# A change to a kernel

A Trainium2 kernel in raw Bass. Each change is traced through the code before it is run; then its result is given, and at the end why.

## The inputs

From the reference program:

~~~python
D_MODEL = 1024
BATCH = 1
SEQ = 512
DEPTH = 2
N_A_LAYERS = DEPTH // 2
N_B_LAYERS = DEPTH - N_A_LAYERS
HEAD_DIM = 64
MIX_WIDTH = D_MODEL
MEM_HEADS = 4
MEM_WIDTH = MEM_HEADS * HEAD_DIM
MAIN_WIDTH = MIX_WIDTH - MEM_WIDTH
CHUNK = 128
A_GROUPS = 6
A_GROUP_DIM = MAIN_WIDTH // A_GROUPS
FOX_HEADS = MAIN_WIDTH // HEAD_DIM
Q_BLOCK = 128
N_MEM = 256
D_FF = -(-8 * D_MODEL // (3 * 256)) * 256
RMS_EPS = 1e-6
LN_EPS = 1e-5
FORGET_BIAS = 4.0
DEPTH_2 = 1
GRID_W = 64
CTX_LEN = 256
RWKV_WIDTH = 512
RWKV_HEAD = 64
RWKV_HEADS = RWKV_WIDTH // RWKV_HEAD
DECAY_LORA = 32
AAA_LORA = 32
GATE_LORA = 96
DIFF_WIDTH = D_MODEL - RWKV_WIDTH
DIFF_HEAD = 64
DIFF_HEADS = DIFF_WIDTH // (2 * DIFF_HEAD)
D_FF_2 = 2816
CONV_W = 3
ROPE_THETA = 10000.0
NORM_EPS = 1e-6
LN_X_EPS = 64e-5
SUBLN_EPS = 1e-5
ATTN_SCALE = DIFF_HEAD ** -0.5
RWKV_COLS = 3 * RWKV_WIDTH + DECAY_LORA + AAA_LORA + GATE_LORA
DIFF_QK = DIFF_HEADS * 2 * DIFF_HEAD
DIFF_V = DIFF_HEADS * 2 * DIFF_HEAD
def setup_inputs(seed=0):
    out = dict(first_inputs(seed))
    for name, value in second_inputs(seed + 1).items():
        if name != "x":
            out[name + "_2"] = value
    return out
def setup_inputs(seed=0):
    import zlib
    import numpy as np
    out = dict(_drawn_inputs(seed))
    spreads = {}
    factors = {'ln_mem': 5.145,
     'ln_v_b': 5.96,
     'b_forget': 28.248,
     'b_mod_2': 3.492,
     'g_pre_mix_2': 6.924,
     'g_post_mix_2': 8.0,
     'g_pre_ffn_2': 5.818,
     'g_post_ffn_2': 8.0,
     'w2_fwd_2': 43.373,
     'a0_fwd_2': 8.0,
     'a2_fwd_2': 5.32,
     'w2_bwd_2': 41.506,
     'a0_bwd_2': 8.0,
     'a2_bwd_2': 5.351,
     'k_a_2': 2.724,
     'r_k_2': 3.559,
     'ln_x_w_2': 200.0,
     'ln_x_b_2': 200.0,
     'lam_q1_2': 8.0,
     'lam_k1_2': 8.0,
     'lam_q2_2': 39.027,
     'lam_k2_2': 8.0,
     'subln_w_2': 200.0,
     'ffn_conv_b_2': 8.0,
     'ln_shared': 5.384,
     'c_ctx_2': 2.803,
     'w0_fwd_2': 6.923,
     'w0_bwd_2': 6.378,
     'k_k_2': 44.321}
    for name, (base, spread) in spreads.items():
        noise = np.random.default_rng([zlib.crc32(name.encode()), seed]).standard_normal(out[name].shape)
        drawn = base * np.exp(spread * noise) if base else spread * noise
        out[name] = jnp.asarray(drawn.astype(out[name].dtype))
    for name, factor in factors.items():
        out[name] = (out[name] * factor).astype(out[name].dtype)
    return out
~~~

## The kernel

This version passes the check below. Parts that the changes do not touch are left out, as marked.

~~~python
from contextlib import ExitStack
import numpy as np
import concourse.bass as bass
from concourse import mybir
F32 = mybir.dt.float32
ALU = mybir.AluOpType
ACT = mybir.ActivationFunctionType
AX_X = mybir.AxisListType.X
P = 128
D = 1024
KD = D // P
S = 512
NM = 256
NC_CTX = 256
D_FF = 2816
KF = D_FF // P
# ... lines 17 to 22 left out
SLOTS = 4
# ... lines 24 to 28 left out
O_VEC = O_CTX + KD * NC_CTX
# ... lines 30 to 50 left out
        self.eng, self.sem, self.count, self.per, self.i, self.k = eng, sem, 0, 0, None, 0
    def link(self, ins):
        ins.then_inc(self.sem, 1)
        if self.i is None:
            self.count += 1
            self.eng.wait_ge(self.sem, self.count)
        else:
            self.k += 1
            self.eng.wait_ge(self.sem, self.i * self.per + (self.count + self.k))
    def enter(self, i, per):
        self.i, self.per, self.k = i, per, 0
    def leave(self, trips):
        assert self.k == self.per, (self.k, self.per)
        self.count += trips * self.per
        self.i = None
class Stream:
    def __init__(self, k, eng):
        self.k, self.eng, self.n, self.i, self.per = k, eng, 0, None, 0
    def enter(self, i, per):
        assert per % SLOTS == 0
        self.i, self.per, self.start = i, per, self.n
    def leave(self, trips):
        assert self.n - self.start == self.per
        self.n = self.start + trips * self.per
        self.i = None
    def load(self, src, kc, cols):
        n, e = self.n, self.eng
        if n >= SLOTS:
            need = 2 * (n - SLOTS + 1)
            e.wait_ge(self.k.half_done, need if self.i is None else self.i * (2 * self.per) + need)
        e.dma_start(self.k.slot(n % SLOTS, kc, cols), src).then_inc(self.k.tile_landed[n % SLOTS], 16)
        self.n += 1
    def take(self, kc, cols):
        n = self.n
        need = 16 * (n // SLOTS + 1)
        if self.i is not None:
            need = self.i * (16 * (self.per // SLOTS)) + need
        self.eng.wait_ge(self.k.tile_landed[n % SLOTS], need)
        self.n += 1
        return self.k.slot(n % SLOTS, kc, cols)
class Kit:
    pass
def view(M, off, *dims):
    n = int(np.prod(dims))
    v = M[:, off:off + n]
    if len(dims) == 1:
        return v
    names = "abcde"[:len(dims)]
    return v.rearrange("p (" + " ".join(names) + ") -> p " + " ".join(names),
                       **{c: d for c, d in zip(names[1:], dims[1:])})
# ... lines 101 to 108 left out
    M = k.M
# ... lines 110 to 122 left out
    M, a = k.M, k.a
# ... lines 124 to 131 left out
    for n, (t, r, cnt, c0, width, src) in enumerate(k.row_sources.values()):
# ... lines 133 to 138 left out
    for n, (blocks, _) in enumerate(turns(k)):
# ... lines 140 to 150 left out
    for n, (_, dst) in enumerate(turns(k)):
# ... lines 152 to 157 left out
        self.src, self.n, self.outs = src, n, outs
        self.sq = view(k.M, scratch, 2, n)
        self.acc = view(k.M, scratch + 2 * n, n)
        self.rstd = view(k.M, scratch + 3 * n, n)
        self.tmp = view(k.M, scratch + 4 * n, 2, n)
        self.before, k.outs = k.outs, k.outs + KD * len(outs)
        self.nth, k.norms = k.norms, k.norms + 1
        self.pth = k.posts
        s = k.norm_sems
        self.squared, self.added, self.summed, self.inverted, self.rooted, self.scaled, self.moved, self.renewed, self.normed = (
            s[x] for x in NORM_SIGNALS)
# ... lines 169 to 183 left out
def norm_tensor(k, pe, j, bank):
    if j.chained:
        for c in range(KD):
            pe.wait_ge(j.squared, KD * j.nth + c + 1)
            pe.matmul(bank[:, :j.n], k.means, j.sq[:, c % 2, :], start=c == 0, stop=c == KD - 1).then_inc(j.added, 1)
        return
    pe.wait_ge(j.added, KD * (j.nth + 1))
    pe.matmul(bank[:, :j.n], k.means, j.acc, start=True, stop=True).then_inc(j.summed, 1)
# ... lines 192 to 203 left out
    for gain, dst, shift in j.outs:
# ... lines 205 to 217 left out
        ins = dve.scalar_tensor_tensor(out=j.tmp[:, c % 2, :], in0=j.src[:, c, :], scalar=gain(c), in1=j.rstd,
                                       op0=ALU.mult, op1=ALU.mult)
# ... lines 220 to 228 left out
class Phase:
    soft = False
    def __init__(self, name, sync=None, tensor=None, vector=None, scalar=None, pool=None):
        self.name, self.sync, self.tensor, self.vector, self.scalar, self.pool = name, sync, tensor, vector, scalar, pool
def block_feature(pe, bank, w, c0, m, rhs, kc, k0=0, start=True, stop=True):
    for q in range(kc):
        mm = pe.matmul(bank, w[:, q, c0:c0 + m], rhs(k0 + q), start=start and q == 0, stop=stop and q == kc - 1)
    return mm
def settle(k, pe, phase):
    for other, s in k.phase_end.items():
        if other != "tensor":
            pe.wait_ge(s, k.phase_index[phase] + 1)
class Lead:
    def __init__(self, phase, norm):
        self.phase, self.norm = phase.name, norm
        phase.soft = True
    def block(self, k, pe, bank, w, rhs):
        for q in range(KD):
            pe.wait_ge(self.norm.normed, self.norm.before + q + 1)
            mm = pe.matmul(bank, w[:, q, 0:P], rhs(q), start=q == 0, stop=q == KD - 1)
        mm.then_inc(k.half_done, 1)
        settle(k, pe, self.phase)
def block_token(pe, bank, act_chunk, w, kc):
    for q in range(kc):
        mm = pe.matmul(bank, act_chunk(q), w[:, q, :], start=q == 0, stop=q == kc - 1)
    return mm
def build(nc, a, out, stop=None, consts=None):
    k = Kit()
    k.a = a
    with ExitStack() as ctx:
        k.M = ctx.enter_context(nc.sbuf_tensor("sbuf", [P, WORDS], F32))
        k.psum = ctx.enter_context(nc.psum_tensor("psum", [P, 8 * 512], F32))
        k.bank = [k.psum[:, 512 * i:512 * (i + 1)] for i in range(8)]
        names = []
        def sem(name):
            names.append(name)
            return ctx.enter_context(nc.semaphore(name))
        k.sem = sem
        M = k.M
# ... lines 268 to 270 left out
        k.lower = M[:, O_CST + 3 * P:O_CST + 4 * P]
        k.H = view(M, O_H, KD, S)
        k.memT = view(M, O_MEM, KD, NM)
        k.ctxT = view(M, O_CTX, KD, NC_CTX)
        k.slot = lambda n, kc, cols: view(M, O_RING + n * SLOT_WORDS, kc, cols)
        k.const_in, k.tok_in, k.rows_in, k.rows_clear = sem("const_in"), sem("tok_in"), sem("rows_in"), sem("rows_clear")
        k.turned, k.turn_read, k.out_sent, k.half_done = sem("turned"), sem("turn_read"), sem("out_sent"), sem("half_done")
        k.dve_steps, k.act_steps, k.pool_steps = sem("dve_steps"), sem("act_steps"), sem("pool_steps")
# ... lines 279 to 284 stand in the diff
            r = 0
            for name, n in rows:
                w = P
                if name in a:
                    h = a[name]
                    src = h.rearrange(" ".join("abcd"[:len(h.shape)]) + " -> (" + " ".join("abcd"[:len(h.shape)]) + ")") if len(h.shape) > 1 else h
                    src = src.rearrange("(c p) -> c p", p=P)
                elif name.startswith("rwkv_tap"):
                    src = a["rwkv_conv_2"][0, int(name[-1]), 0:12 * P].rearrange("(c p) -> c p", p=P)
                elif name.startswith("ffn_tap"):
                    src = a["ffn_conv_2"][0, int(name[-1])].rearrange("(c p) -> c p", p=P)
                elif name == "rwkv_wl_taps":
                    src, w = a["rwkv_conv_2"][0, :, 1536:1568], 32
                    k.row_sources["rwkv_al_taps"] = (t, r, n, 64, 32, a["rwkv_conv_2"][0, :, 1568:1600])
                else:
                    src, w = a["rwkv_conv_2"][0, :, 1600:1696], 96
# ... lines 301 to 309 left out
        block = ctx.enter_context(nc.Block())
        def boundary(eng, me, n):
            eng.drain().then_inc(k.phase_end[me], 1)
            for other, s in k.phase_end.items():
                if other != me and not (me == "tensor" and phases[n].soft):
                    eng.wait_ge(s, n + 1)
        @block.sync
        def _(sp):
# ... lines 318 to 322 left out
        def _(pe):
# ... lines 324 to 329 left out
        def _(dve):
# ... lines 331 to 336 left out
        def _(act):
# ... lines 338 to 343 left out
        def _(pool):
# ... lines 345 to 349 left out
A_A = O_ARENA
A_B = A_A + KD * S
A_MIX = A_B + KD * S
A_Y = A_MIX + KD * S
A_HID = A_Y + KD * S
A_SCR = A_HID + KF * S
A_TMP = A_SCR + 6 * S
assert A_TMP + 4 * S <= WORDS
A_MN = A_HID
A_KM = A_MN + KD * NM
A_VM = A_KM + 2 * NM
A_QM = A_VM + 2 * NM
A_V = A_QM + 2 * S
# ... lines 363 to 370 left out
def norm_phase(k, name, jobs, post=None):
# ... lines 372 to 391 left out
    return Phase(name, tensor=tensor, scalar=scalar, vector=vector, pool=pool)
def square_scalar(k, act, j, copied, c, i=None):
    act.wait_ge(copied[0], at(i, 2, copied[1] + c + 1))
    act.wait_ge(j.added, at(i, 2, KD * j.nth + c - 1))
    src = j.src[:, bass.ds(at(i, 2, c), 1), :].rearrange("p a b -> p (a b)") if i is not None else j.src[:, c, :]
    act.activation(j.sq[:, c % 2, :], src, ACT.Square).then_inc(j.squared, 1)
def square_vector(k, dve, j, c, i=None):
    dve.wait_ge(j.squared, at(i, 2, KD * j.nth + c + 1))
    dve.wait_ge(j.added, at(i, 2, KD * j.nth + c))
    dve.tensor_tensor(j.acc, j.acc, j.sq[:, c % 2, :], ALU.add).then_inc(j.added, 1)
def make_norm(k, name, src, n, outs, scratch, after=None):
    j = Norm(k, name, src, n, outs, scratch)
    if not outs:
        k.posts += 1
    j.chained = after is not None
    if j.chained:
        j.src_post = after.pth
    else:
        j.sth, k.sums = k.sums, k.sums + 1
    return j
def mem_projection(k, L):
    t0 = k.plan
# ... lines 414 to 442 left out
    return Phase(phase.name, sync=sync, tensor=steps, vector=vector, scalar=phase.scalar, pool=phase.pool)
# ... lines 444 to 447 left out
    t0 = k.plan
    k.plan += 7
    M = k.M
    A, U, V, QM = view(M, A_A, KD, S), view(M, A_B, 6, S), view(M, A_V, 4, MAIN), view(M, A_QM, 2, S)
# ... lines 452 to 462 left out
        for h, half in enumerate(halves):
# ... lines 464 to 486 left out
        for h, half in enumerate(halves):
# ... lines 488 to 501 left out
    M = k.M
# ... lines 503 to 535 left out
    M = k.M
# ... lines 537 to 562 left out
    M = k.M
# ... lines 564 to 567 left out
    scored, maxed, raised, summed_inv, ready, turned, copied, valued, taken = (
        k.sem(f"{s.name}_{x}") for x in ("scored", "maxed", "raised", "inv", "ready", "turned", "copied", "valued", "taken"))
# ... lines 570 to 624 left out
    def take(dve, h):
        dve.wait_ge(valued, h + 1)
        dve.tensor_copy(s.out(h), k.bank[5 + h % 2][rows(h), :]).then_inc(taken, 1)
# ... lines 628 to 645 left out
    return Phase(s.name, tensor=tensor, vector=vector, scalar=scalar)
def mem_attention(k, L):
    M = k.M
# ... lines 649 to 657 left out
    M = k.M
# ... lines 659 to 667 left out
def input_projection_b(k, lead):
    t0 = k.plan
    k.plan += 11
    M = k.M
    A, B = view(M, A_A, KD, S), view(M, A_B, KD, S)
# ... lines 673 to 683 left out
    def tensor(k, pe):
        for h, half in enumerate(halves):
# ... lines 686 to 690 left out
            X = B if half[0] in "kvf" else A
# ... lines 692 to 705 left out
    def scalar(k, act):
        for h, half in enumerate(halves):
            act.wait_ge(k.half_done, 2 * t0 + h + 1)
            bank = k.bank[h % 4][:, :]
            if half[0] == "v":
                _, c, t = half
# ... lines 712 to 719 left out
            else:
                dst = {"k": K, "q": Q, "m": QM}[half[0]][:, half[1], :]
# ... lines 722 to 728 left out
        self.w, self.first = w, first
# ... lines 730 to 732 left out
def forget_phase(k):
    M = k.M
    Z = view(M, A_NEGC, S)
    E, R = view(M, A_SCR, S), view(M, A_SCR + S, S)
# ... lines 737 to 747 left out
    def scalar(k, act):
        act.wait_ge(a, 1)
        k.act.link(act.activation(E[0:12, :], E[0:12, :], ACT.Exp, scale=-1.0))
        act.activation(E[0:12, :], E[0:12, :], ACT.Ln, bias=1.0).then_inc(b, 1)
    return Phase("forget", vector=vector, scalar=scalar)
def output_projection(k, name, w, post):
    t0 = k.plan
    k.plan += 4
    MIX, Y = view(k.M, A_MIX, KD, S), view(k.M, A_Y, KD, S)
    read = k.sem(f"{name}_read")
# ... lines 758 to 760 left out
    def tensor(k, pe):
        for b in range(KD):
            if b % 2 == 0:
                wt = k.pe_stream.take(KD, 256)
            if b >= 4:
                pe.wait_ge(read, b - 3)
            block_feature(pe, k.bank[b % 4][:, :], wt, (b % 2) * P, P, lambda q: MIX[:, q, :], KD).then_inc(k.half_done, 1)
    def vector(k, dve):
        k.dve.link(dve.memset(post.acc, 0.0))
        for b in range(KD):
            dve.wait_ge(k.half_done, 2 * t0 + b + 1)
            dve.tensor_copy(Y[:, b, :], k.bank[b % 4][:, :]).then_inc(read, 1)
            square_vector(k, dve, post, b)
    def scalar(k, act):
# ... lines 775 to 924 stand in the diff
    k.plan = 0
    k.ws_in, k.bf_in = k.sem("spatial_in"), k.sem("b_forget_in")
    k.bf = M[0:12, O_SML + 200:O_SML + 201]
    k.scrap = M[0:1, O_SML + 202:O_SML + 203]
    A, B, Y, MN = view(M, A_A, KD, S), view(M, A_B, KD, S), view(M, A_Y, KD, S), view(M, A_MN, KD, NM)
    g = lambda name, base: (lambda c: col(k, name, base + c))
    ad = Adaptive(k)
    ph = []
    for L in range(2):
# ... lines 934 to 942 left out
        if stop == f"mix{L}":
            return ph
        post = make_norm(k, f"mix_post{L}", Y, S, [], A_SCR)
        ph.append(output_projection(k, f"output_projection{L}", k.a["w_out"][L], post))
        pre = make_norm(k, f"ffn_pre{L}", k.H, S, [(g("ln_ffn_pre", 8 * L), A, None)], A_HID, after=post)
        ph.append(ad.part(k, norm_phase(k, f"ffn_norm{L}", [pre], post=(post, g("ln_mix_post", 8 * L))), (0, 3)))
        lead = Lead(ph[-1], pre)
# ... lines 950 to 961 stand in the diff
        else:
            nxt = make_norm(k, "second_norm", k.H, S, [(lambda c: derived_col(k, "gx", c), A, lambda c: mod_col(k, c))], A_HID, after=post)
            ph.append(ad.part(k, norm_phase(k, f"layer_norm{L}", [nxt], post=(post, g("ln_ffn_post", 8 * L))), (0, 3)))
            k.adaptive, k.second_lead = ad, Lead(ph[-1], nxt)
        if stop == f"h{L}":
            return ph
    return ph
T_ALL = NC_CTX + S
# ... lines 970 to 972 left out
CH = 64
# ... lines 974 to 979 left out
D_PT = D_ROPE + P + 2 * S
D_P = D_PT + 2 * TT * S
D_LAM = D_P + 4 * T_ALL
assert D_LAM + 256 <= WORDS
R_R = A_Y
R_K = R_R + 4 * T_ALL
R_V = R_K + 4 * T_ALL
R_KK = R_V + 4 * T_ALL
R_WA = R_KK + 4 * T_ALL
R_GL = R_WA + T_ALL
R_YB = R_GL + S
R_TMP = R_YB + 4 * S
# ... lines 992 to 1003 left out
TILES = {}
_off = 0
for _n, _w in (("x1", 2 * CH), ("y1", 2 * CH), ("gram", 8 * CH), ("level", LEVELS * 2 * CH), ("eye", CH),
               ("sums", 4 * CH), ("headsum", P)):
    TILES[_n] = _off
    _off += _w
N_MASK = _off
# ... lines 1011 to 1023 stand in the diff
              ("SA", 512)])
MOD_DERIVED = ("gx", "gc", "gf", "pm", "pf")
class Adaptive:
    def __init__(self, k):
        self.done = 0
        self.rows_out, self.turned = k.sem("mod_rows_out"), k.sem("mod_turned")
        self.rows = view(k.M, A_TMP, 1024)[0:2, :]
        self.silu = k.sem("cond_silu")
        self.SIL, self.MOD = view(k.M, O_MOD + 144, KD, 2), view(k.M, O_MOD, 48, 2)
        self.w = k.a["w_mod_2"][0].rearrange("(c p) n -> p c n", p=P)
    def part(self, k, phase, split):
        g, t0, rows = self.done, k.plan, self.rows
# ... lines 1036 to 1048 left out
        def tensor(k, pe):
            if g == 0:
                pe.wait_ge(self.silu, 1)
            first = 0
            for n, step in zip(split + (4 - sum(split),), steps + [None]):
                for t in range(first, first + n):
                    wt = k.pe_stream.take(KD, 256)
                    for q in range(KD):
                        mm = pe.matmul(out[:, 256 * t:256 * t + 256], self.SIL[:, q, :], wt[:, q, :], start=q == 0, stop=q == KD - 1)
                        if q in (3, KD - 1):
                            mm.then_inc(k.half_done, 1)
# ... lines 1060 to 1076 left out
        def vector(k, dve):
# ... lines 1078 to 1080 left out
            bias = k.M[:, O_VEC + VCOL["b_mod_2"] + 8 * g:O_VEC + VCOL["b_mod_2"] + 8 * g + 8].rearrange("p (c o) -> p c o", o=1)
# ... lines 1082 to 1084 left out
        return Phase(phase.name, sync=sync, tensor=tensor, vector=vector, scalar=scalar, pool=phase.pool)
    def derive(self, k, dve, g):
        vec = lambda name, n=KD: k.M[:, O_VEC + VCOL[name]:O_VEC + VCOL[name] + n].rearrange("p (c o) -> p c o", o=1)
# ... lines 1088 to 1095 left out
def mod_col(k, c, which=0):
    o = O_MOD + 2 * c + which
    return k.M[:, o:o + 1]
def derived_col(k, name, c):
    o = O_MOD + 96 + 8 * MOD_DERIVED.index(name) + c
    return k.M[:, o:o + 1]
def diff_projection(k, lead):
    t0 = k.plan
    k.plan += 6
    M = k.M
    A, C = view(M, A_A, KD, S), k.ctxT
    Q, K, V = view(M, D_Q, 4, S), view(M, D_K, 4, T_ALL), view(M, D_V, TT, 512)
# ... lines 1108 to 1111 left out
    T = view(M, D_PT, 8, S)
    L = view(M, D_LAM, 4, HEAD)
# ... lines 1114 to 1131 left out
        for h, half in enumerate(halves):
# ... lines 1133 to 1158 left out
        for h, half in enumerate(halves):
# ... lines 1160 to 1189 left out
    M = k.M
# ... lines 1191 to 1195 left out
    scored, maxed, raised, ready, turned, copied, valued, taken = (
        k.sem(f"diff_{x}") for x in ("scored", "maxed", "raised", "ready", "turned", "copied", "valued", "taken"))
# ... lines 1198 to 1250 left out
    def take(dve, h):
        dve.wait_ge(valued, h + 1)
        dve.tensor_copy(MIX[:, 4 + h, :], k.bank[6 + h % 2]).then_inc(taken, 1)
# ... lines 1254 to 1273 left out
    M = k.M
    O = view(M, A_MIX, KD, S)[:, 4:8, :]
    SQ = view(M, D_PT, 4, S)
    squared, summed, inv, rooted = (k.sem(f"diffpost_{x}") for x in ("squared", "summed", "inverted", "rooted"))
# ... lines 1278 to 1300 left out
    def tile(name, rows, off, n):
        o = R_MASK + TILES[name] + off
        return k.M[rows, o:o + n]
# ... lines 1304 to 1311 left out
        for slot in (0, 2):
# ... lines 1313 to 1315 left out
        sp.dma_start(tile("sums", rows, h * CH, CH), const("incl", rows, 0, CH)).then_inc(k.rwkv_in, 16)
        sp.dma_start(tile("sums", rows, other.start, CH), const("strict", rows, other.start, CH)).then_inc(k.rwkv_in, 16)
    gram = tile("gram", everything, 0, 8 * CH).rearrange("p (d s w) -> p d s w", d=2, s=4)
    for slot, name in ((1, "neg"), (3, "incl")):
        sp.dma_start(gram[:, :, slot, :], const(name, everything, 0, 2 * CH).rearrange("p (d w) -> p d w", d=2)).then_inc(k.rwkv_in, 16)
    sp.dma_start(tile("sums", everything, P, P), const("strict", everything, 0, P)).then_inc(k.rwkv_in, 16)
# ... lines 1322 to 1324 left out
    t0 = k.plan
    k.plan += 7
    M = k.M
    A, C = view(M, A_A, KD, S), k.ctxT
# ... lines 1329 to 1331 left out
    free, centred = k.sem("rwkv_bank_free"), k.sem("rwkv_centred")
# ... lines 1333 to 1335 left out
    scaled, squared, summed, rooted, floored = (k.sem(f"kk_{x}") for x in ("scaled", "squared", "summed", "rooted", "done"))
# ... lines 1337 to 1452 left out
        mm = pe.matmul(out[h], lhsT[h], rhs[h], start=start, stop=stop)
    return mm
def rwkv_loop(k):
    M = k.M
    v = lambda o, *d: view(M, o, *d)
    src = {n: v(o, 4, T_ALL) for n, o in (("R", R_R), ("K", R_K), ("V", R_V), ("KK", R_KK))}
    WA, W2A = v(R_WA, T_ALL), v(R_W2A, 2, 512)
    AR = [[v(RW["AR"] + 1024 * (2 * n + d), 4, 2, 2, CH) for d in range(2)] for n in range(2)]
    B = [[v(RW["B"] + 512 * (2 * n + d), 4, 2, CH) for d in range(2)] for n in range(2)]
# ... lines 1462 to 1464 left out
    X, Y = [x[:, 0] for x in XY], [x[:, 1] for x in XY]
# ... lines 1466 to 1468 left out
    T, KTK, BTK, KV, SA = (v(RW[x], 8, CH) for x in ("T", "KTK", "BTK", "KV", "SA"))
# ... lines 1470 to 1477 left out
    both = lambda name, w: mask(k, name, 0, 2 * w).rearrange("p (d w) -> p d w", d=2).unsqueeze(2).broadcast_to([P, 2, 4, w])
    split = lambda ap: ap.rearrange("p (d f) t -> p d f t", d=2)
    half = lambda d: slice(4 * d, 4 * d + 4)
# ... lines 1481 to 1497 left out
        wait = lambda name, value: pe.wait_ge(sems[name], value)
# ... lines 1499 to 1670 left out
        wait = lambda name, value: act.wait_ge(sems[name], value)
# ... lines 1672 to 1690 left out
        def tokens_copied(value, dst, bank, scale=1.0):
# ... lines 1692 to 1729 left out
        wait = lambda name, value: dve.wait_ge(sems[name], value)
# ... lines 1731 to 1912 left out
def second_block_phases(k, stop):
    M = k.M
    k.rope_in, k.rwkv_in = k.sem("rope_in"), k.sem("rwkv_in")
    A, Y = view(M, A_A, KD, S), view(M, A_Y, KD, S)
# ... lines 1917 to 1923 left out
        return ph
    post = make_norm(k, "mix_post2", Y, S, [], A_SCR)
    ph.append(output_projection(k, "output_projection2", k.a["w_out_2"][0], post))
    pre = make_norm(k, "ffn_pre2", k.H, S, [(lambda c: derived_col(k, "gf", c), A, lambda c: mod_col(k, 24 + c))], A_HID, after=post)
    ph.append(k.adaptive.part(k, norm_phase(k, "ffn_norm2", [pre], post=(post, lambda c: derived_col(k, "pm", c))), (0, 3)))
    lead = Lead(ph[-1], pre)
    if stop == "hmix2":
        return ph
# ... lines 1932 to 1940 stand in the diff
    X = view(k.M, A_A, 4, D)
    turned, copied = k.sem("out_turned"), k.sem("out_copied")
    o = out[0].rearrange("(t p) d -> t p d", p=P)
    def tensor(k, pe):
        for n in range(8):
            if n >= 4:
                pe.wait_ge(copied, n - 3)
            for j in range(4):
# ... lines 1949 to 1951 left out
    def vector(k, dve):
        for n in range(8):
            dve.wait_ge(turned, n + 1)
            dve.tensor_copy(X[:, n // 2, (n % 2) * 512:(n % 2 + 1) * 512], k.bank[n % 4][:, :]).then_inc(copied, 1)
    def sync(k, sp):
        for t in range(4):
            sp.wait_ge(copied, 2 * t + 2)
# ... lines 1959 to 2020 left out
~~~

## The check

Each version is built for the chip and then run in the instruction-level simulator with its race detector on. The run must end, and the outputs must be finite and agree with the reference within bounds. A version can fail by a data race, a semaphore race, a deadlock, NaN or inf, wrong values, a read of memory that it has not written, or a refusal by the build. The simulator fills memory that was never written with NaN and refuses most reads of bytes that still belong to an earlier tile.

## Change 1, to the kernel above

~~~diff
--- before.py
+++ after.py
@@ -279,6 +279,7 @@
         k.norms, k.sums, k.posts, k.outs = 0, 0, 0, 0
         k.norm_sems = {s: sem(f"norm_{s}") for s in NORM_SIGNALS}
         k.tile_landed = [sem(f"tile_landed{i}") for i in range(SLOTS)]
+        k.up, k.down = {x: sem(f"up_{x}") for x in UP_SIGNALS}, {x: sem(f"down_{x}") for x in DOWN_SIGNALS}
         k.phase_end = {e: sem(f"phase_end_{e}") for e in ("tensor", "vector", "scalar", "pool")}
         k.row_sources = {}
         for t, rows in enumerate(ROWS):
@@ -775,150 +776,360 @@
         for b in range(KD):
             square_scalar(k, act, post, (read, 0), b)
     return Phase(name, sync=sync, tensor=tensor, vector=vector, scalar=scalar)
-def paired_units(k, eng, chains, unit):
-    trips = KF // 4
-    with eng.Fori(0, trips) as i:
-        for c, n in chains:
-            c.enter(i, n)
-        for u in range(2):
-            unit(i, u)
-    for c, n in chains:
-        c.leave(trips)
-    unit(None, 2 * trips)
 def at(i, per, off):
     return off if i is None else i * per + off
-def ffn_up(k, name, w1, w2, c1, c2, tmp, lead, conv=None, aside=None):
+def regions(areas, wanted):
+    out, areas = {}, [list(x) for x in areas]
+    for name, n in wanted:
+        area = next(x for x in areas if x[1] - x[0] >= n)
+        out[name] = area[0]
+        area[0] += n
+    return out
+F_TH = (A_B, A_B + KF // 2 * 256, None, A_TMP)
+F_FREE = A_B + KF * 256
+F_ASIDE = A_TMP + KF // 2 * 256
+N2 = S // 2
+UNITS = KF // 2
+UP_ORDER = [(p, t) for p in (1, 2, 6, 5, 7, 4, 3) for t in range(2)][:-1]
+UP_SUMS = [(1, 0), (2, 0), (1, 1), (2, 1), (3, 0), (3, 1), (4, 0), (4, 1)]
+ADDS = ("c11", "u2", "v2", "u3", "c22", "c21", "c12")
+LAST_READ = {2: "c11", 6: "u2", 5: "c22", 7: "u3", 4: "c21", 3: "c12"}
+UP_SIGNALS = ("product", "sum", "act_sum", "copied", "added", "centred", "tapped", "gated", "hidden")
+DOWN_ORDER = (1, 2, 4, 6, 5, 7, 3)
+DOWN_SIGNALS = ("product", "sum", "copied", "added")
+def token_sums(dve, B, T):
+    B11, B12, B21, B22 = B
+    T1, T2, T4 = T
+    return [lambda: dve.tensor_tensor(T1, B12, B11, ALU.subtract), lambda: dve.tensor_tensor(T2, B22, T1, ALU.subtract),
+            lambda: dve.tensor_tensor(B12, B22, B12, ALU.subtract), lambda: dve.tensor_tensor(T4, B21, T2, ALU.subtract)]
+def hidden_quarters(k, pairs=slice(0, UNITS)):
+    HID = view(k.M, A_HID, UNITS, 2, S)[:, pairs]
+    TH = [view(k.M, o, UNITS, N2)[:, pairs] for o in F_TH if o is not None]
+    return (HID[:, :, 0, 0:N2], HID[:, :, 0, N2:S], HID[:, :, 1, 0:N2], HID[:, :, 1, N2:S]), TH
+def ffn_up(k, name, nth, w1, w2, c1, c2, lead, conv=None, aside=None):
     t0 = k.plan
-    k.plan += KF
-    M = k.M
-    A, HID, T = view(M, A_A, KD, S), view(M, A_HID, KF, S), view(M, tmp, 4, S)
+    k.plan += 2 * UNITS
+    M, s, gate = k.M, k.up, 1 if conv else 0
+    A, HID = view(M, A_A, KD, S), view(M, A_HID, KF, S)
+    mem = regions([(F_FREE, A_HID), (A_SCR, A_TMP)], [("TA", 3 * 4 * N2), ("S", 4 * 512), ("CP", 6 * N2), ("TG", 2 * S), ("CT", 4 * S)])
+    TA, SB, CP = view(M, mem["TA"], 3, 4, N2), view(M, mem["S"], 2, 2, 512), view(M, mem["CP"], 2, 3, N2)
+    TG, CT = view(M, mem["TG"], 2, S), view(M, mem["CT"], 2, 2, S)
     w1 = w1.rearrange("(c p) n -> p c n", p=P)
     w2 = w2.rearrange("(c p) n -> p c n", p=P)
-    free, gated, centred, tapped = (k.sem(f"{name}_{x}") for x in ("banks_free", "gated", "centred", "tapped"))
+    B = (A[:, 0:4, 0:N2], A[:, 0:4, N2:S], A[:, 4:8, 0:N2], A[:, 4:8, N2:S])
+    rhs_of = {1: B[0], 2: B[2], 6: TA[:, 1], 5: TA[:, 0], 7: B[1], 4: TA[:, 2], 3: B[3]}
+    full_order = UP_ORDER + [(3, 1)]
+    running = lambda u, p, t: len(full_order) * u + full_order.index((p, t))
+    bank_of = lambda u, p, t: k.bank[running(u, p, t) % 8][:, 0:N2]
+    def nth_of(order, u, *what):
+        return (nth * UNITS + u) * len(order) + order.index(what) + 1
+    product = lambda u, p, t: nth_of(UP_ORDER, u, p, t)
+    summed = lambda u, i, t: nth_of(UP_SUMS, u, i, t)
+    copied = lambda u, t: 2 * (nth * UNITS + u) + t + 1
+    added = lambda u, c, t: 2 * (len(ADDS) * (nth * UNITS + u) + ADDS.index(c)) + t + 1
+    conv_unit = lambda u, n: 4 * u + n
+    gated = lambda u, n: 2 * (UNITS * nth + u) + n
+    def tile(u, t):
+        return k.slot((t0 + 2 * u + t) % SLOTS, KD, 256)
+    def quarters(u, t):
+        w = tile(u, t)
+        return w[:, 0:4, 0:P], w[:, 4:8, 0:P], w[:, 0:4, P:256], w[:, 4:8, P:256]
+    def sums(t, i):
+        return SB[:, t, i - 1, :].rearrange("p (c m) -> p c m", c=4)
+    def wait_tile(eng, u, t):
+        n = t0 + 2 * u + t
+        eng.wait_ge(k.tile_landed[n % SLOTS], 16 * (n // SLOTS + 1))
+    def wait_product(eng, u, p, t):
+        if (p, t) == (3, 1):
+            eng.wait_ge(k.half_done, 2 * (t0 + 2 * u + 2))
+        else:
+            eng.wait_ge(s["product"], product(u, p, t))
     def sync(k, sp):
-        def unit(i, u):
+        for u in range(UNITS):
             for w, c in ((w1, c1), (w2, c2)):
-                k.sp_stream.load(w[:, :, c + 256 * u:][:, :, bass.ds(at(i, 512, 0), 256)], KD, 256)
-        paired_units(k, sp, [(k.sp_stream, 4)], unit)
+                k.sp_stream.load(w[:, :, c + 256 * u:c + 256 * u + 256], KD, 256)
     def tensor(k, pe):
-        pe.sem_inc(free, 2)
-        def unit(i, u):
-            pe.wait_ge(free, at(i, 2, u + 1))
-            for g in range(2):
-                wt = k.pe_stream.take(KD, 256)
-                for b in range(2):
-                    if u == g == b == 0:
-                        lead.block(k, pe, k.bank[0], wt, lambda q: A[:, q, :])
-                        continue
-                    block_feature(pe, k.bank[4 * (u % 2) + 2 * g + b][:, :], wt, b * P, P, lambda q: A[:, q, :],
-                                  KD).then_inc(k.half_done, 1)
-        paired_units(k, pe, [(k.pe_stream, 4)], unit)
+        def weights(u, p, t):
+            A11, A12, A21, A22 = quarters(u, t)
+            return {1: A11, 2: A12, 6: sums(t, 2), 5: sums(t, 1), 7: A21, 4: A22, 3: A12}[p]
+        def wait_bank(u, p, t):
+            n = running(u, p, t) - 8
+            if n >= 0:
+                v, (q, x) = n // len(full_order), full_order[n % len(full_order)]
+                if q == 1:
+                    pe.wait_ge(s["copied"], copied(v, x))
+                else:
+                    pe.wait_ge(s["added"], added(v, LAST_READ[q], x))
+        for u in range(UNITS):
+            for p, t in full_order:
+                wait_bank(u, p, t)
+                if p == 1:
+                    wait_tile(pe, u, t)
+                elif p == 2 and u == t == 0:
+                    settle(k, pe, lead.phase)
+                elif p in (6, 5, 7, 3):
+                    pe.wait_ge(s["sum"], summed(u, {6: 2, 5: 1, 7: 3, 3: 4}[p], t))
+                if u == t == 0 and p in (5, 6, 7, 4):
+                    pe.wait_ge(s["act_sum"], 4 * nth + {5: 1, 6: 2, 7: 3, 4: 4}[p])
+                w, rhs, bank = weights(u, p, t), rhs_of[p], bank_of(u, p, t)
+                for q in range(4):
+                    if u == 0 and p == 1 and t == 0:
+                        pe.wait_ge(lead.norm.normed, lead.norm.before + q + 1)
+                    mm = pe.matmul(bank, w[:, q, :], rhs[:, q, :], start=q == 0, stop=q == 3)
+                    if (p, t, q) == (3, 1, 0):
+                        mm.then_inc(k.half_done, 2)
+                mm.then_inc(k.half_done, 2) if (p, t) == (3, 1) else mm.then_inc(s["product"], 1)
+        k.pe_stream.n += 2 * UNITS
+    def copies(k, act, u):
+        for t in range(2):
+            wait_product(act, u, 1, t)
+            if u >= 1:
+                act.wait_ge(s["added"], added(u - 1, "u2", t))
+            act.activation(CP[:, t, 0, :], bank_of(u, 1, t), ACT.Copy).then_inc(s["copied"], 1)
     def scalar(k, act):
-        def unit(i, u):
-            for b in range(2):
-                act.wait_ge(k.half_done, at(i, 8, 2 * t0 + 4 * u + b + 1))
-                if b == 0:
-                    act.wait_ge(free, at(i, 2, u + 1))
-                act.activation(T[:, 2 * (u % 2) + b, :], k.bank[4 * (u % 2) + b][:, :], ACT.Silu).then_inc(gated, 1)
         if aside:
             norm_scalar(k, act, aside)
-        paired_units(k, act, [], unit)
+        for u in range(UNITS):
+            copies(k, act, u)
+            for n, (b, c) in enumerate(((1, "c21"), (0, "c12"))):
+                act.wait_ge(s["added"], added(u, c, gate))
+                act.activation(TG[:, b, :], TG[:, b, :], ACT.Silu).then_inc(s["gated"], 1)
+    def conv_scalar(k, act):
+        for u in range(UNITS):
+            copies(k, act, u)
+            if u >= 1:
+                act.wait_ge(s["hidden"], nth * UNITS + u)
+            for n, b in enumerate((1, 0)):
+                for t in range(2):
+                    act.wait_ge(s["added"], added(u, ("c21", "c12")[n], t))
+                    act.activation(conv_out(u, t, b), CT[:, t, b, :], ACT.Identity, scale=vec(u, b, t, "tap1"),
+                                   bias=vec(u, b, t, "bias")).then_inc(s["centred"], 1)
+            for n, b in enumerate((1, 0)):
+                act.wait_ge(s["tapped"], conv_unit(u, 2 * n + gate + 1))
+                act.activation(TG[:, b, :], TG[:, b, :], ACT.Silu).then_inc(s["gated"], 1)
+    def vec(u, b, t, what):
+        c = O_VEC + conv[t][what] + 2 * u + b
+        return M[:, c:c + 1]
+    def conv_out(u, t, b):
+        return TG[:, b, :] if t == gate else HID[:, 2 * u + b, :]
     def vector(k, dve):
-        def unit(i, u):
-            for b in range(2):
-                dve.wait_ge(k.half_done, at(i, 8, 2 * t0 + 4 * u + 2 + b + 1))
-                dve.wait_ge(gated, at(i, 4, 2 * u + b + 1))
-                bank = k.bank[4 * (u % 2) + 2 + b][:, :]
-                dst = HID[:, bass.ds(at(i, 4, 2 * u + b), 1), :].rearrange("p a b -> p (a b)")
-                ins = dve.tensor_tensor(dst, bank, T[:, 2 * (u % 2) + b, :], ALU.mult)
-            ins.then_inc(free, 1)
+        def raw(u, t, b):
+            if conv:
+                return CT[:, t, b, :]
+            return TG[:, b, :] if t == gate else HID[:, 2 * u + b, :]
+        def weight_sums(u):
+            for i, t in UP_SUMS[0:6]:
+                A11, A12, A21, A22 = quarters(u, t)
+                if i == 1:
+                    wait_tile(dve, u, t)
+                    if u >= 1:
+                        wait_product(dve, u - 1, 5, t)
+                    ins = dve.tensor_tensor(sums(t, 1), A21, A22, ALU.add)
+                elif i == 2:
+                    dve.wait_ge(s["sum"], summed(u, 1, t))
+                    ins = dve.tensor_tensor(sums(t, 2), sums(t, 1), A11, ALU.subtract)
+                else:
+                    ins = dve.tensor_tensor(A21, A11, A21, ALU.subtract)
+                ins.then_inc(s["sum"], 1)
+                yield
+        def last_sums(u):
+            for t in range(2):
+                A12 = quarters(u, t)[1]
+                wait_product(dve, u, 2, t)
+                dve.wait_ge(s["sum"], summed(u, 2, t))
+                dve.tensor_tensor(A12, A12, sums(t, 2), ALU.subtract).then_inc(s["sum"], 1)
+        def add(u, c):
+            p, b, n = {"c11": (2, 0, 0), "u2": (6, None, 1), "v2": (5, 0, 1), "u3": (7, None, 2), "c22": (5, 1, 1),
+                       "c21": (4, 1, 0), "c12": (3, 0, 1)}[c]
+            for t in range(2):
+                out = CP[:, t, n, :] if b is None else raw(u, t, b)[:, n * N2:n * N2 + N2]
+                base = {"c11": CP[:, t, 0, :], "u2": CP[:, t, 0, :], "v2": CP[:, t, 1, :], "u3": CP[:, t, 1, :],
+                        "c22": CP[:, t, 2, :], "c21": CP[:, t, 2, :], "c12": out}[c]
+                if c in ("c11", "u2"):
+                    dve.wait_ge(s["copied"], copied(u, t))
+                else:
+                    dve.wait_ge(s["added"], added(u, {"v2": "u2", "u3": "u2", "c22": "u3", "c21": "u3", "c12": "v2"}[c], t))
+                wait_product(dve, u, p, t)
+                dve.tensor_tensor(out, base, bank_of(u, p, t), ALU.add).then_inc(s["added"], 1)
+        def gated_products(u):
+            dve.wait_ge(s["added"], added(u, "c12", 1))
+            for n, b in enumerate((1, 0)):
+                dve.wait_ge(s["gated"], gated(u, n + 1))
+                h = HID[:, 2 * u + b, :]
+                ins = dve.tensor_tensor(h, h, TG[:, b, :], ALU.mult)
+            k.dve.link(ins)
+        def conv_products(u):
+            for n, b in enumerate((1, 0)):
+                for t in range(2):
+                    x, y = CT[:, t, b, :], conv_out(u, t, b)
+                    dve.wait_ge(s["added"], added(u, "c12", 1))
+                    dve.wait_ge(s["centred"], conv_unit(u, 2 * n + t + 1))
+                    k.dve.link(dve.scalar_tensor_tensor(out=y[:, 1:S], in0=x[:, 0:S - 1], scalar=vec(u, b, t, "tap0"), in1=y[:, 1:S],
+                                                        op0=ALU.mult, op1=ALU.add))
+                    dve.scalar_tensor_tensor(out=y[:, 0:S - 1], in0=x[:, 1:S], scalar=vec(u, b, t, "tap2"), in1=y[:, 0:S - 1],
+                                             op0=ALU.mult, op1=ALU.add).then_inc(s["tapped"], 1)
+            dve.wait_ge(s["tapped"], conv_unit(u, 4))
+            for n, b in enumerate((1, 0)):
+                dve.wait_ge(s["gated"], gated(u, n + 1))
+                h = HID[:, 2 * u + b, :]
+                ins = dve.tensor_tensor(h, h, TG[:, b, :], ALU.mult)
+            k.dve.link(ins)
+        def hidden_sums(u):
+            t1, t2, t3, t4 = token_sums(dve, *hidden_quarters(k, slice(u, u + 1)))
+            k.dve.link(t1())
+            k.dve.link(t2())
+            t3()
+            t4().then_inc(s["hidden"], 1)
         if aside:
             norm_add_vector(k, dve, aside)
-        paired_units(k, dve, [], unit)
-    def vec(i, u, b, half, what):
-        return M[:, bass.ds(at(i, 4, O_VEC + conv[half][what] + 2 * u + b), 1)]
-    def conv_scalar(k, act):
-        def unit(i, u):
-            for half in range(2):
-                for b in range(2):
-                    act.wait_ge(k.half_done, at(i, 8, 2 * t0 + 4 * u + 2 * half + b + 1))
-                    if half == 0 and b == 0:
-                        act.wait_ge(free, at(i, 2, u + 2))
-                    act.activation(T[:, 2 * half + b, :], k.bank[4 * (u % 2) + 2 * half + b][:, :], ACT.Identity,
-                                   scale=vec(i, u, b, half, "tap1"), bias=vec(i, u, b, half, "bias")).then_inc(centred, 1)
-            for b in range(2):
-                act.wait_ge(tapped, at(i, 4, 2 * u + b + 1))
-                act.activation(T[:, 2 + b, :], T[:, 2 + b, :], ACT.Silu).then_inc(gated, 1)
-        paired_units(k, act, [], unit)
-    def conv_vector(k, dve):
-        def unit(i, u):
-            for half in range(2):
-                for b in range(2):
-                    dve.wait_ge(centred, at(i, 8, 4 * u + 2 * half + b + 1))
-                    bank, t = k.bank[4 * (u % 2) + 2 * half + b], T[:, 2 * half + b, :]
-                    k.dve.link(dve.scalar_tensor_tensor(out=t[:, 1:S], in0=bank[:, 0:S - 1], scalar=vec(i, u, b, half, "tap0"),
-                                                        in1=t[:, 1:S], op0=ALU.mult, op1=ALU.add))
-                    ins = dve.scalar_tensor_tensor(out=t[:, 0:S - 1], in0=bank[:, 1:S], scalar=vec(i, u, b, half, "tap2"),
-                                                   in1=t[:, 0:S - 1], op0=ALU.mult, op1=ALU.add)
-                    if half == 1:
-                        ins.then_inc(tapped, 1)
-                    else:
-                        k.dve.link(ins)
-            for b in range(2):
-                dve.wait_ge(gated, at(i, 4, 2 * u + b + 1))
-                dst = HID[:, bass.ds(at(i, 4, 2 * u + b), 1), :].rearrange("p a b -> p (a b)")
-                ins = dve.tensor_tensor(dst, T[:, b, :], T[:, 2 + b, :], ALU.mult)
-            ins.then_inc(free, 1)
-        paired_units(k, dve, [(k.dve, 12)], unit)
-    return Phase(name, sync=sync, tensor=tensor, vector=conv_vector if conv else vector,
-                 scalar=conv_scalar if conv else scalar)
-def ffn_down(k, name, w, post, aside=None):
+        first = weight_sums(0)
+        t1, t2, t3, t4 = token_sums(dve, B, [TA[:, i] for i in range(3)])
+        t1().then_inc(s["act_sum"], 1)
+        next(first)
+        dve.wait_ge(s["act_sum"], 4 * nth + 1)
+        t2().then_inc(s["act_sum"], 1)
+        for _ in range(3):
+            next(first)
+        t3().then_inc(s["act_sum"], 1)
+        next(first)
+        dve.wait_ge(s["act_sum"], 4 * nth + 2)
+        t4().then_inc(s["act_sum"], 1)
+        next(first)
+        for u in range(UNITS):
+            last_sums(u)
+            add(u, "c11")
+            if u >= 1:
+                hidden_sums(u - 1)
+            add(u, "u2")
+            add(u, "v2")
+            if u + 1 < UNITS:
+                for _ in weight_sums(u + 1):
+                    pass
+            for c in ("u3", "c22", "c21", "c12"):
+                add(u, c)
+            (conv_products if conv else gated_products)(u)
+        hidden_sums(UNITS - 1)
+    ph = Phase(name, sync=sync, tensor=tensor, vector=vector, scalar=conv_scalar if conv else scalar)
+    ph.soft = True
+    return ph
+def ffn_down(k, name, nth, w, post, up, aside=None):
     t0 = k.plan
     k.plan += 16
-    HID, Y = view(k.M, A_HID, KF, S), view(k.M, A_Y, KD, S)
-    w = w.rearrange("(h c p) n -> p h c n", h=2, p=P)
-    free = k.sem(f"{name}_free")
-    KH = KF // 2
+    M, s, G = k.M, k.down, KD // 2
+    Y = view(M, A_Y, KD, S)
+    w = w.rearrange("(j h p) n -> p h j n", h=2, p=P)
+    SB = {1: view(M, A_A, UNITS, P), 2: view(M, A_A + UNITS * P, UNITS, P), 4: view(M, F_FREE, UNITS, P)}
+    CP = view(M, F_FREE + UNITS * P, 3, N2)
+    B, TH = hidden_quarters(k)
+    rhs_of = {1: B[0], 2: B[2], 6: TH[1], 5: TH[0], 7: B[1], 4: TH[2], 3: B[3]}
+    order = [(0, 1)]
+    for g in range(G):
+        order += [(g, 2), (g, 4), (g, 6), (g, 5), (g, 7)] + ([(g + 1, 1)] if g + 1 < G else []) + [(g, 3)]
+    bank_of = lambda g, p: k.bank[(order.index((g, p)) + 2) % 7][:, 0:N2]
+    product = lambda g, p: nth * len(order) + order.index((g, p)) + 1
+    added = lambda g, c: (nth * G + g) * len(ADDS) + ADDS.index(c) + 1
+    copied = lambda g: nth * G + g + 1
+    summed = lambda g, i: 4 * (nth * G + g) + i
+    def tile(g, what):
+        return k.slot((t0 + 4 * g + ("11", "12", "22", "21").index(what)) % SLOTS, UNITS, P)
+    def wait_tile(eng, g, what):
+        n = t0 + 4 * g + ("11", "12", "22", "21").index(what)
+        eng.wait_ge(k.tile_landed[n % SLOTS], 16 * (n // SLOTS + 1))
     def sync(k, sp):
-        with sp.Fori(0, KD // 2) as i:
-            k.sp_stream.enter(i, 4)
-            for b in range(2):
-                for h in range(2):
-                    k.sp_stream.load(w[:, h, :, b * P:][:, :, bass.ds(i * 256, P)], KH, P)
-        k.sp_stream.leave(KD // 2)
+        for g in range(G):
+            for h, b in ((0, 0), (1, 0), (1, 1), (0, 1)):
+                c = 256 * g + P * b
+                k.sp_stream.load(w[:, h, :, c:c + P], UNITS, P)
     def tensor(k, pe):
-        if aside:
-            norm_tensor(k, pe, aside, k.bank[7])
-        pe.sem_inc(free, 2)
-        with pe.Fori(0, KD // 2) as i:
-            k.pe_stream.enter(i, 4)
-            for b in range(2):
-                pe.wait_ge(free, i * 2 + (b + 1))
-                for h in range(2):
-                    wt = k.pe_stream.take(KH, P)
-                    for q in range(KH):
-                        mm = pe.matmul(k.bank[b][:, :], wt[:, q, :], HID[:, KH * h + q, :],
-                                       start=h == 0 and q == 0, stop=h == 1 and q == KH - 1)
-                        if q in (5, KH - 1):
-                            mm.then_inc(k.half_done, 1)
-        k.pe_stream.leave(KD // 2)
+        for n, (g, p) in enumerate(order):
+            if n >= 7:
+                h, q = order[n - 7]
+                if q == 1:
+                    pe.wait_ge(s["copied"], copied(h))
+                else:
+                    pe.wait_ge(s["added"], added(h, LAST_READ[q]))
+            if (g, p) == (0, 1):
+                pe.wait_ge(k.up["added"], 2 * (len(ADDS) * ((nth + 1) * UNITS - 1) + ADDS.index("c22")) + 1)
+            elif (g, p) == (0, 2):
+                settle(k, pe, up)
+                if aside:
+                    norm_tensor(k, pe, aside, k.bank[7])
+            if p in (1, 2, 4):
+                wait_tile(pe, g, {1: "11", 2: "12", 4: "22"}[p])
+            else:
+                pe.wait_ge(s["sum"], summed(g, {6: 2, 5: 4, 7: 4, 3: 4}[p]))
+            lhs = {1: "11", 2: "12", 4: "22", 7: "21"}
+            wt = tile(g, lhs[p]) if p in lhs else SB[{6: 2, 5: 1, 3: 4}[p]]
+            for q in range(UNITS):
+                if n == 0:
+                    pe.wait_ge(k.up["hidden"], nth * UNITS + q + 1)
+                mm = pe.matmul(bank_of(g, p), wt[:, q, :], rhs_of[p][:, q, :], start=q == 0, stop=q == UNITS - 1)
+                if q == 0 and p == 5:
+                    mm.then_inc(k.half_done, 6)
+                elif q == 0 and p == 3:
+                    mm.then_inc(k.half_done, 2)
+            mm.then_inc(s["product"], 1)
+        k.pe_stream.n += 4 * G
     def vector(k, dve):
+        def weight_sums(g):
+            A11, A12, A21, A22 = (tile(g, x) for x in ("11", "12", "21", "22"))
+            for x in ("11", "12", "22", "21"):
+                wait_tile(dve, g, x)
+            if g >= 1:
+                dve.wait_ge(s["product"], product(g - 1, 5))
+            dve.tensor_tensor(SB[1], A21, A22, ALU.add).then_inc(s["sum"], 1)
+            dve.wait_ge(s["sum"], summed(g, 1))
+            dve.tensor_tensor(SB[2], SB[1], A11, ALU.subtract).then_inc(s["sum"], 1)
+            dve.tensor_tensor(A21, A11, A21, ALU.subtract).then_inc(s["sum"], 1)
+            dve.wait_ge(s["sum"], summed(g, 2))
+            if g >= 1:
+                dve.wait_ge(s["product"], product(g - 1, 3))
+            dve.tensor_tensor(SB[4], A12, SB[2], ALU.subtract).then_inc(s["sum"], 1)
+        def add(g, c):
+            p, b, n = {"c11": (2, 0, 0), "u2": (6, None, 1), "v2": (5, 0, 1), "u3": (7, None, 2), "c22": (5, 1, 1),
+                       "c21": (4, 1, 0), "c12": (3, 0, 1)}[c]
+            out = CP[:, n, :] if b is None else Y[:, 2 * g + b, n * N2:n * N2 + N2]
+            base = {"c11": CP[:, 0, :], "u2": CP[:, 0, :], "v2": CP[:, 1, :], "u3": CP[:, 1, :], "c22": CP[:, 2, :],
+                    "c21": CP[:, 2, :], "c12": out}[c]
+            if c in ("c11", "u2"):
+                dve.wait_ge(s["copied"], copied(g))
+            else:
+                dve.wait_ge(s["added"], added(g, {"v2": "u2", "u3": "u2", "c22": "u3", "c21": "u3", "c12": "v2"}[c]))
+            dve.wait_ge(s["product"], product(g, p))
+            dve.tensor_tensor(out, base, bank_of(g, p), ALU.add).then_inc(s["added"], 1)
         if aside:
             norm_root_vector(k, dve, aside, k.bank[7])
             norm_scale_vector(k, dve, aside)
         k.dve.link(dve.memset(post.acc, 0.0))
-        with dve.Fori(0, KD // 2) as i:
-            for b in range(2):
-                dve.wait_ge(k.half_done, i * 8 + (2 * t0 + 4 * b + 4))
-                dve.tensor_copy(Y[:, bass.ds(i * 2 + b, 1), :].rearrange("p a b -> p (a b)"),
-                                k.bank[b][:, :]).then_inc(free, 1)
-                square_vector(k, dve, post, b, i)
+        weight_sums(0)
+        for g in range(G):
+            for c in ADDS[:-1]:
+                add(g, c)
+            square_vector(k, dve, post, 2 * g)
+            add(g, "c12")
+            if g + 1 < G:
+                weight_sums(g + 1)
+            square_vector(k, dve, post, 2 * g + 1)
     def scalar(k, act):
         if aside:
             norm_root_scalar(k, act, aside)
-        with act.Fori(0, KD // 2) as i:
-            for b in range(2):
-                square_scalar(k, act, post, (free, 2), b, i)
+        def copy(g):
+            act.wait_ge(s["product"], product(g, 1))
+            if g >= 1:
+                act.wait_ge(s["added"], added(g - 1, "u2"))
+            act.activation(CP[:, 0, :], bank_of(g, 1), ACT.Copy).then_inc(s["copied"], 1)
+        def square(g, b):
+            act.wait_ge(s["added"], added(g, ("c12", "c21")[b]))
+            n = KD * post.nth + 2 * g + 1 - b
+            act.wait_ge(post.added, n - 1)
+            act.activation(post.sq[:, 1 - b, :], post.src[:, 2 * g + b, :], ACT.Square).then_inc(post.squared, 1)
+        for g in range(G):
+            if g == 0:
+                copy(0)
+            if g + 1 < G:
+                copy(g + 1)
+            square(g, 1)
+            square(g, 0)
     return Phase(name, sync=sync, tensor=tensor, vector=vector, scalar=scalar)
 def first_block_phases(k, stop):
     M = k.M
@@ -950,12 +1161,12 @@
         if stop == f"hmix{L}":
             return ph
         if L == 0:
-            aside = make_norm(k, "mem_norm1", k.memT, NM, [(g("ln_mem", 8), k.memT, None)], A_B)
+            aside = make_norm(k, "mem_norm1", k.memT, NM, [(g("ln_mem", 8), k.memT, None)], F_ASIDE)
         else:
-            aside = make_norm(k, "ctx_norm", k.ctxT, NC_CTX, [(lambda c: derived_col(k, "gc", c), k.ctxT, lambda c: mod_col(k, c, 1))], A_B)
-        ph.append(ffn_up(k, f"ffn_up{L}", k.a["w_ffn_gate"][L], k.a["w_ffn_up"][L], 0, 0, A_TMP, lead, aside=aside))
+            aside = make_norm(k, "ctx_norm", k.ctxT, NC_CTX, [(lambda c: derived_col(k, "gc", c), k.ctxT, lambda c: mod_col(k, c, 1))], F_ASIDE)
+        ph.append(ffn_up(k, f"ffn_up{L}", L, k.a["w_ffn_gate"][L], k.a["w_ffn_up"][L], 0, 0, lead, aside=aside))
         post = make_norm(k, f"ffn_post{L}", Y, S, [], A_SCR)
-        ph.append(ffn_down(k, f"ffn_down{L}", k.a["w_ffn_down"][L], post, aside))
+        ph.append(ffn_down(k, f"ffn_down{L}", L, k.a["w_ffn_down"][L], post, f"ffn_up{L}", aside))
         if L == 0:
             nxt = make_norm(k, "mix_norm1", k.H, S, [(g("ln_shared", 0), B, None), (g("ln_mix_pre", 8), A, None)], A_MIX, after=post)
             ph.append(beside(norm_phase(k, f"layer_norm{L}", [nxt], post=(post, g("ln_ffn_post", 8 * L))), mem_projection(k, 1), 1))
@@ -1011,13 +1222,6 @@
 R_W2A = R_MASK + N_MASK
 R_G2 = R_W2A + 1024
 assert R_G2 + 512 <= A_MIX
-def regions(areas, wanted):
-    out, areas = {}, [list(x) for x in areas]
-    for name, n in wanted:
-        area = next(x for x in areas if x[1] - x[0] >= n)
-        out[name] = area[0]
-        area[0] += n
-    return out
 RW = regions([(R_TMP, WORDS), (A_A, A_B), (O_RING, O_VEC)],
              [("AR", 4096), ("X", 2048), ("B", 2048), ("K", 2048), ("GB", 2048), ("GK", 2048), ("LOFF", LEVELS * 512),
               ("SIG", 1024), ("RATE", 1024), ("VTK", 1024), ("S", 1024), ("T", 512), ("KTK", 512), ("BTK", 512), ("KV", 512),
@@ -1932,9 +2136,9 @@
     conv = [{"tap0": VCOL["ffn_tap0"] + off, "tap1": VCOL["ffn_tap1"] + off, "tap2": VCOL["ffn_tap2"] + off,
              "bias": VCOL["ffn_conv_b_2"] + off} for off in (0, KF)]
     w = k.a["w_up_2"][0]
-    ph.append(ffn_up(k, "ffn_up2", w, w, 0, D_FF, A_TMP, lead, conv))
+    ph.append(ffn_up(k, "ffn_up2", 2, w, w, 0, D_FF, lead, conv))
     post = make_norm(k, "ffn_post2", Y, S, [], A_SCR)
-    ph.append(ffn_down(k, "ffn_down2", k.a["w_down_2"][0], post))
+    ph.append(ffn_down(k, "ffn_down2", 2, k.a["w_down_2"][0], post, "ffn_up2"))
     ph.append(norm_phase(k, "layer_norm2", [], post=(post, lambda c: derived_col(k, "pf", c))))
     return ph
 def final_phase(k, out):
~~~

### Trace

1. The hunks in order.
 - `build` adds `k.up` (9 semaphores) and `k.down` (4).
 - The large hunk drops `paired_units`. It moves `regions` up and adds the `F_*` offsets, the orders and `token_sums`.
 - It rewrites `ffn_up` and `ffn_down` as seven half-size products per pair of output blocks. These touch the weight ring, A_A, A_B to A_HID, A_HID, A_SCR, A_TMP and all banks. `ffn_up` becomes soft.
 - The callers pass `nth`, the up phase's name, and `F_ASIDE` as the aside scratch.
 - The old `regions` is removed.

2. Algebra. `quarters` gives A11, A12 (second K half), A21, A22. S1=A21+A22, S2=S1-A11, S3=A11-A21, S4=A12-S2. T1=B12-B11, T2=B22-T1, T3=B22-B12, T4=B21-T2, the last negated. With U2=P1+P6 and U3=U2+P7: c11=P1+P2, v2=U2+P5, c12=v2+P3, c22=U3+P5, c21=U3+P4. The negated T4 makes the plus in c21 right. `rhs_of` maps 6 to T2, 5 to T1, 7 to T3 (in B12's place) and 4 to T4. In `ffn_down`, `"(j h p) n -> p h j n"` splits K into even and odd chunks, as `HID[:, :, 0, ...]` and `HID[:, :, 1, ...]` do. Values agree.

3. Space in `ffn_up`. F_FREE is A_B+5632 and A_HID is A_B+12288, so 6656 words: TA 3072, S 2048, CP 1536, remainder 0. A_SCR has 3072: TG 1024 and CT 2048, remainder 0. TH takes A_B to A_B+5632 and A_TMP to A_TMP+2816. The aside takes 6*256=1536 from A_TMP+2816, which ends at A_TMP+4352. The printed assert covers only A_TMP+2048. WORDS is on an omitted line, so this total cannot be formed. RW's regions also draw on words up to WORDS from R_TMP, which suggests a margin but proves none.

4. Up banks. `full_order` has 14 entries, and bank is running%8. Unit 0: (1,0)->0, (1,1)->1, (2,0)->2, up to (5,1)->7, then (7,0)->0 after `copied(0,0)`. Unit 1: (1,0) is 14, bank 6, and waits for 6=(5,0) by c22. (5,0) is 20 and waits for 12=(3,0) by c12. Unit 10 ends at 153. P5 is read by v2 and then c22, so c22 is rightly its last reader. One group holds each bank, so `start` clears nobody else's bits.

5. Does a wait form a cycle? DVE in unit u runs last_sums, c11, hidden(u-1), u2, v2, weight_sums(u+1), u3 onwards. last_sums needs product (2,t). PE reaches it after unit u-1's u3, already done. weight_sums(u+1) needs tiles whose slots unit u-1 released, and product (5,t) of u. PE (3,t) needs sums from last_sums. ACT copies(u+1) follow silu(u), which needs c12(u). No edge points backwards.

6. Counters. `sum` rises in the order of UP_SUMS: the generator for unit 0 gives six (1+3+1+1), last_sums gives 7 and 8, unit 1 gives 9 to 14. `product` has 13 per unit, since (3,1) reports on half_done. `added` has 14, `gated` 2, `hidden` 1. `centred` and `tapped` occur only for nth=2, so counting from zero is right. All other bases include nth.

7. Ring. At (3,1) q=0 half_done gains 2, then 2 at the end: 4 for two tiles. The first increment follows every read of tile t=0, because matmuls complete in program order, as the Trainium skill's TensorE page states. DVE's reads precede PE's through `sum`. In `ffn_down`, 6 come at P5 q=0, after P1, P2, P4 and a wait for sum 4, so tiles 11, 12, 22 are free. Two come at P3 q=0, after P7 read tile 21. That is 8 for four tiles. The load's `2 * (n - SLOTS + 1)` matches. Each `then_inc` sits on a separate matmul. Increments of 2 and 6 on a matmul are new. The overview gives compute semaphores an increment of 1, without saying that the builder refuses more, so a small doubt stays.

8. In-place tile writes. A21 becomes S3 after S1 read it, since DVE waits for sum 1 before S2, and PE reads it after sum 3. A12 becomes S4 after `wait_product(dve, u, 2, t)`. S1 and S2 are overwritten after P5, which follows P6. All closed.

9. Activations. DVE starts T1 only past the boundary with the lead phase. PE's early (1,0) waits on `normed` for chunks 0 to 3, reading columns 0:256. T3 writes columns 256:512. (2,0) settles first. But (1,1) also runs before `settle`, into bank 1, where the old code wrote only bank 0. The banks of `norm_phase` and `Adaptive.part` are on omitted lines. Nothing printed shows bank 1 in use then.

10. Gated units. Silu for b=1 waits c21 (after c22), and for b=0 c12. The product waits `gated`, and the next c11 overwrites TG later on DVE. In the convolution, ACT writes TG and HID from CT after `added`, and after `hidden` of u-1, hence after the old product. The taps wait `centred`, and the silu waits tapped 4u+2 or 4u+4. T1 and T2 in hidden_sums are linked before their readers.

11. Early start of down. (0,1) uses bank 2 and waits for up's c22, t=0, of unit 10. Running 146=(5,0) is bank 2's last use, so it is free. It reads HID B11 after `hidden` for each pair. (0,2) settles, and then the aside uses bank 7, outside the mod-7 set. Before that only tile 11 and HID are read.

12. Down schedule. The 28 products have lookback 7: n=7 (0,3) waits copied(0), n=8 (1,2) waits c11(0), n=13 (2,1) waits copied(1). weight_sums(1) waits product (0,5) for S1 and S2, and (0,3) for S4. ACT runs copy(1) before square(0,1); copy(1) needs n=6 and u2(0), neither depending on that square. copy(2) follows square(0,0), and DVE's weight_sums(1) precedes its wait for that square. No cycle.

13. Down memory. SB1 and SB2 fill 2816 words of A_A. SB4 and CP end at A_B+7808, below A_Y at A_B+8192. Squares: b=1 uses slot 0 as chunk 2g, b=0 slot 1, matching `c % 2` in square_vector, with waits n-1. Semaphores: 15 removed, 13 added.

14. Weighing. No certain fault was found. The riskiest new access is the early down product into bank 2, closed by `pe.wait_ge(k.up["added"], ...)` at c22. What stays open is bank 1 before settle, the end of A_TMP, and increments above 1. The forecast is a pass.

Verdict before the run: it passes the check (chance of passing: 75 in 100).

### Result

The version passed the check. It also gave the right result on a Trainium2 chip.

## Why change 1 passed

A near version failed with a data race:

~~~text
PsumBankConflict: PSUM bank conflict (core 0): PE WRITE(psum) and the earlier DVE READ(psum) both use PSUM bank 2, partitions 0-31, and nothing orders them: the earlier instruction is DVE instruction #524 and engine PE is only synchronized with DVE instructions through #519.
Prior Instruction I-14066 : DVE TensorTensor wait:S[up_product]>=137 out=[dt.float32@sbuf_set+46336:[[53100, 128], [1, 256]]] in=[dt.float32@sbuf_set+33280:[[53100, 128], [1, 256]], dt.float32@psum_set+1024:[[4096, 128], [1, 256]]] op=AluOpType.add  update:S[up_added]++1
[cut]
~~~

From that version to this one:

~~~diff
--- before.py
+++ after.py
@@ -1050,5 +1050,5 @@
                     pe.wait_ge(s["added"], added(h, LAST_READ[q]))
             if (g, p) == (0, 1):
-                pe.wait_ge(k.up["added"], (2 * (nth + 1) * UNITS - 2) * len(ADDS))
+                pe.wait_ge(k.up["added"], 2 * (len(ADDS) * ((nth + 1) * UNITS - 1) + ADDS.index("c22")) + 1)
             elif (g, p) == (0, 2):
                 settle(k, pe, up)
~~~

The easiest place to break is `ffn_down`'s first product, `(0, 1)`, which runs before `settle(k, pe, up)`. Its bank is `(0 + 2) % 7`, bank 2. In the last up unit, running 146 is `(5, 0)`, and 146 % 8 is also 2. Bank 2 is then read by v2 and again by c22, so the start must follow c22 for t=0.

For `nth` = 0 the passing wait is 2 * (7 * 10 + 4) + 1 = 149, exactly `added(10, "c22", 0)`. The near version waited for (2 * 1 * 11 - 2) * 7 = 140, which covers units 0 to 9 only.

The message shows the gap: nothing orders PE's write to bank 2 after a DVE add's read of it, with `S[up_product]>=137`. That is `product(10, 5, 0)` = 10 * 13 + 7, so the read is of P5. Instruction #524 is likely c22 for t=0. PE's last bank wait, for `(3, 1)`, already reached u2 for t=1 (likely #519). Next come two v2 adds, two u3 adds, then c22.

The code decides which bank is shared. The rule that two engines may not use one bank and quadrant unordered comes from the message and the Trainium skill's PSUM page. The passing version also gave the right result on a chip; the near version on a chip is not run.

The trace in hindsight. The forecast was right. Step 11 decided it: it named bank 2, running 146 and the wait for c22 at t=0, the very place where the near version failed.

The result settles step 7's doubt: increments of 2 and 6 on a matmul were accepted. It also settles step 9's question on bank 1 before `settle` and step 3's end of A_TMP+4352, at least for this build and run. Both of those rested on left-out lines, as the trace said.

To carry over. When a phase starts a matmul before the settling wait, work out which earlier product last used that PSUM bank and check that the wait's number covers that product's last reader, not merely the preceding unit.
